# A change to a kernel

A Trainium2 kernel in raw Bass. Each change is traced through the code before it is run; then its result is given, and at the end why.

## The inputs

From the reference program:

~~~python
D_MODEL = 1024
BATCH = 1
SEQ = 512
DEPTH = 1
N_MOD = 6
EPS = 1e-6
GM_CHUNK = 128
GM_HEAD = 128
GM_GROUPS = D_MODEL // GM_HEAD
GM_WIDTH = GM_GROUPS * GM_HEAD
SSM_INNER = 2 * D_MODEL
SSM_HEAD_DIM = 64
SSM_HEADS = SSM_INNER // SSM_HEAD_DIM
SSM_GROUPS = 8
SSM_STATE = 128
SSM_CONV = 4
SSM_CHUNK = 128
CONV_DIM = SSM_INNER + 2 * SSM_GROUPS * SSM_STATE
D_FF = 4 * D_MODEL
IN_SIZES = (GM_WIDTH, GM_WIDTH, SSM_INNER, CONV_DIM, SSM_HEADS, D_MODEL, D_MODEL)
IN_WIDTH = sum(IN_SIZES)
CHUNK = 64
D_MIX = D_MODEL
D_POOL = D_MIX // 2
POOL_WINDOWS = (2, 4, 8, 16)
N_POOL_GROUPS = len(POOL_WINDOWS)
POOL_GROUP = D_POOL // N_POOL_GROUPS
D_RWKV = D_MIX - D_POOL
RWKV_HEAD = 64
N_RWKV_HEADS = D_RWKV // RWKV_HEAD
DECAY_LORA = 64
AAA_LORA = 64
D_SHIFT = 3 * D_RWKV + DECAY_LORA + AAA_LORA
D_IN = 2 * D_POOL + D_SHIFT + D_RWKV
NORM_EPS = 1e-6
GN_EPS = 64e-5
_drawn_inputs = setup_inputs
def setup_inputs(seed=0):
    out = dict(first_inputs(seed))
    for name, value in second_inputs(seed + 1).items():
        if name != "x":
            out[name + "_2"] = value
    return out
def setup_inputs(seed=0):
    import zlib
    import numpy as np
    out = dict(_drawn_inputs(seed))
    spreads = {}
    factors = {'b_mod': 2.683,
     'gm_norm_w': 8.0,
     'gm_bs': 3.859,
     'conv_b': 8.0,
     'd_skip': 5.315,
     'ssm_norm_w': 5.3,
     'pool_scale_2': 3.527,
     'a0_2': 3.133,
     'k_k_2': 6.323,
     'gn_gain_2': 3.035,
     'gn_bias_2': 7.32}
    for name, (base, spread) in spreads.items():
        noise = np.random.default_rng([zlib.crc32(name.encode()), seed]).standard_normal(out[name].shape)
        drawn = base * np.exp(spread * noise) if base else spread * noise
        out[name] = jnp.asarray(drawn.astype(out[name].dtype))
    for name, factor in factors.items():
        out[name] = (out[name] * factor).astype(out[name].dtype)
    return out
~~~

## The kernel

This version passes the check below. Parts that the changes do not touch are left out, as marked.

~~~python
from contextlib import ExitStack
import concourse.bass as bass
from concourse import mybir
F32 = mybir.dt.float32
F32R = mybir.dt.float32r
BF16 = mybir.dt.bfloat16
U8 = mybir.dt.uint8
ALU = mybir.AluOpType
ACTF = mybir.ActivationFunctionType
P = 128
EM05 = 0.6065306597126334
T = 512
NC = 4
D = 1024
KT = 8
NEG = -1.0e30
DONE = object()
# ... lines 18 to 25 left out
K7 = (0, 1, 2, 4, 5, 6, 3)
REST = 4
def build_program(nc, A, out, blocks):
# ... lines 29 to 31 left out
    def sem(name):
        return ctx.enter_context(nc.semaphore(name))
# ... lines 34 to 52 left out
    small = sb("small", [P, 64])
# ... lines 54 to 57 left out
    Hh = sb("Hh", [P, KT, T], F32R)
    Hl = sb("Hl", [P, KT, T], F32R)
    tmp = [sb(f"tmp{i}", [P, T]) for i in range(3)]
    acc = sb("acc", [P, T])
    rb = sb("rb", [P, T])
    EPS, GEPS, EPS2, warm = small[:, 0:1], small[:, 1:2], small[:, 2:3], small[:, 60:61]
# ... lines 64 to 81 left out
    sqb = region(82, *((f"sqb{i}", [P, T]) for i in range(8)))
    nrm = region(68, *((f"nrm{i}", [P, T]) for i in range(2)))
    wsT, wraw = region(74, ("wsT", [P, KT, P]), ("wraw", [P, KT, P]))
    GA, = region(82, ("GA", [P, KT, T]))
    GB, = region(32, ("GB", [P, KT, T]))
    R2h, R2l = region(48, ("R2h", [P, KT, T], F32R), ("R2l", [P, KT, T], F32R))
    YBh, YBl = region(0, ("YBh", [P, 16, T], F32R), ("YBl", [P, 16, T], F32R))
# ... lines 89 to 94 left out
    names2 = [("KR0", [P, 2, T]), ("KR1", [P, 2, T]), ("bt0", [P, T]), ("bt1", [P, T]),
              ("kt0", [P, T]), ("kt1", [P, T]), ("VT", [P, T]), ("Vn", [P, T]), ("Bn", [P, T]), ("Kn", [P, T]),
# ... lines 97 to 109 stand in the diff
    WSG, WA, WCS, WIP, WK = (Z[f"wk{i}"] for i in range(5))
    WKK, WR = acc, rb
# ... lines 112 to 114 left out
    PS = ctx.enter_context(nc.psum_tensor("PS", [P, 8, T], F32))
    BK = [PS[:, i, :] for i in range(8)]
# ... lines 117 to 119 left out
    def put(fill, tile, at, name, ap, n):
        fill.append((pr[tile][at:at + n, :], ap))
        where[name] = (tile, at)
        return at + n
    at = 0
    for name, ap, n in (("c", vec("c"), 8), ("b_mod", vec("b_mod"), 48), ("conv_b", vec("conv_b"), 32),
                        ("gm_norm_w", vec("gm_norm_w"), 8), ("ssm_norm_w", vec("ssm_norm_w"), 16),
                        ("final_norm_w", vec1("final_norm_w"), 8), ("norm_gain_2", vec("norm_gain_2"), 8)):
        at = put(fill1, 1, at, name, ap, n)
    put(fill2, 0, 0, "conv_w", A["conv_w"].rearrange("a k (n p) -> (a k n) p", p=P), 128)
    at = 0
    for name, ap, n in (("pool_scale_2", vec("pool_scale_2"), 4), ("shift_mu_2", vec("shift_mu_2"), 13),
# ... lines 132 to 136 left out
        at = put(fill2, 2, at, name, ap, n)
    rC = at
    def colr(name, m, n):
        tile, r0 = where[name]
        return (pcA, pcB, pcC)[tile][:, r0 + m:r0 + m + n]
    def col(name, m):
        return colr(name, m, 1)
# ... lines 144 to 193 left out
    s_dve, s_act, s_pool = sem("s_dve_own"), sem("s_act_own"), sem("s_pool_own")
    s_pt, s_pc = sem("s_par_turned"), sem("s_par_cols")
# ... lines 196 to 211 left out
    s_spread, s_nb, s_hfree = sem("s_spread"), sem("s_nb"), sem("s_h_free")
    s_relu, s_f2 = sem("s_relu"), sem("s_relu2")
# ... lines 214 to 221 stand in the diff
    s_id, s_gr, s_gc, s_avc, s_avd = (sem(n) for n in ("s_id", "s_gram", "s_gcopy", "s_av_act", "s_av_dve"))
# ... lines 223 to 225 left out
    s_gm, s_gmd, s_gs, s_gn = (sem(n) for n in ("s_gm", "s_gmd", "s_gs", "s_gn"))
    s_gt, s_pu, s_pg, s_pm, s_py = (sem(n) for n in ("s_gt", "s_pool_u", "s_pool_g", "s_pool_m", "s_pool_y"))
    s_xo, s_xg, s_o8 = sem("s_xo"), sem("s_xg"), sem("s_o8")
    s_ott, s_ot, s_od, s_out = sem("s_out_turned"), sem("s_ot_act"), sem("s_ot_dve"), sem("s_out")
    ring, freed_by = {}, [(s_xt0, 8)] * 3
    def turn(name, sm, value, bank=None):
        b = len(ring) % 3 if bank is None else bank
        ring[name] = (BK[b], *freed_by[b])
# ... lines 234 to 326 left out
    DT, AA, CU, NCU, EC, WE, EL, SC = (dts[:, i, :] for i in range(8))
# ... lines 328 to 396 left out
    def pool_program(pool):
# ... lines 398 to 420 left out
        own = 0
# ... lines 422 to 454 left out
            m2(pool.tensor_copy(Z["id64"][64 * i:64 * i + 64, :], ident[64 * i:64 * i + 64, 64 * i:64 * i + 64]))
# ... lines 456 to 467 left out
        mt = Z["mt"]
# ... lines 469 to 486 left out
        for m8, base, step, mult in ((M_LO, -1, -1, 1), (M_SU, -1, 1, -1), (M_U, 0, 1, -1)):
# ... lines 488 to 496 left out
    def pe_program(pe):
        side, main = [iter(())], [iter(())]
# ... lines 499 to 504 left out
        def gemm(name, xh, xl, base=None, at=(), order=None, free=False):
            bank, fs, fv = ring[name]
            pe.wait_ge(fs, fv)
            first, end = tile0[name], last_tile(name)
            for t in range(first, end):
                s = t % 3
                kt = tiles[t].shape[1]
                pe.wait_ge(s_whi, t + 1)
                pe.wait_ge(s_wlo, t + 1)
                for k in (order or range(kt)):
                    kk = (t - first) * KT + k
                    at_k = order.index(k) if order else kk
                    if base is not None:
                        pe.wait_ge(s_hi, base + at_k + 1)
                        pe.wait_ge(s_lo, base + at_k + 1)
                    pe.matmul(bank[:, :], whi[s][:, k, :], xh[:, kk, :], start=kk == 0, stop=False)
                    pe.matmul(bank[:, :], whi[s][:, k, :], xl[:, kk, :], start=False, stop=False)
                    last = pe.matmul(bank[:, :], wlo[s][:, k, :], xh[:, kk, :], start=False,
                                     stop=t == end - 1 and k == (order or range(kt))[-1])
                    if k == (order or range(kt))[-1]:
                        last.then_inc(s_tile, 1)
                    elif free:
                        last.then_inc(s_hfree, 1)
                    if k in at:
                        step()
            return bank
# ... lines 531 to 734 left out
        ALL = range(KT)
# ... lines 736 to 849 left out
        bd = Z["bd"]
# ... lines 851 to 853 left out
        def low_rank(f, q, name):
            bank, fs, fv = ring[(name, f)]
# ... lines 856 to 858 left out
        def head_sums(name, src):
            bank, fs, fv = ring[name]
            pe.wait_ge(fs, fv)
            pe.matmul(bank[:, :], bd[:, :], src[:, :], start=True, stop=True).then_inc(s_hs, 1)
        def pooled(m):
            bank, fs, fv = ring[("pm", m)]
            pe.wait_ge(fs, fv)
# ... lines 866 to 890 stand in the diff
        QUADS = [(par, h) for par in range(2) for h in range(2)]
        def rwkv(f):
            KR, bt, kt = Z[f"KR{f % 2}"], Z[f"bt{f % 2}"], Z[f"kt{f % 2}"]
            Vn, Bn, Kn, KA, QG = (Z[n] for n in ("Vn", "Bn", "Kn", "KA", "QG"))
            Ln, Xx, Tt, AU, RB, RK, Ww = (Z[n] for n in ("Ln", "Xx", "Tt", "AU", "RB", "RK", "Ww"))
            Pb, Sb, CS, Rp, I64, YT = (Z[n] for n in ("Pb", "Sb", "CS", "Rp", "id64", "YT"))
# ... lines 897 to 923 left out
            pe.wait_ge(s_shift, shiftn[("v2", f)])
            pe.wait_ge(s_gs, 2 * f)
# ... lines 926 to 997 left out
                                   start=False, stop=True)
# ... lines 999 to 1004 stand in the diff
                    pe.wait_ge(s_pe, 2 * f + 1)
# ... lines 1006 to 1019 left out
                if c == 3:
                    for j in range(4):
                        for par, h in QUADS:
# ... lines 1023 to 1028 stand in the diff
                j, par = divmod(c, 2)
                ms = pe.matmul(BK[5 + par][:, j * 64:(j + 1) * 64], Sb[:, c, :], Rp[:, c, :], start=False, stop=c >= 6,
                               skip_group_check=True)
            ms.then_inc(s_y, 1)
            yield
# ... lines 1034 to 1042 stand in the diff
        for f in range(4):
            main[0] = prep(f)
            for n, m in WINDOWS[f]:
                if (n, m) == ("k", 0):
# ... lines 1047 to 1057 stand in the diff
        t = tile0[("o8", 0)]
        s = t % 3
        pe.wait_ge(s_whi, t + 1)
        pe.wait_ge(s_wlo, t + 1)
        pe.wait_ge(s_hi, B_Y + 8)
        pe.wait_ge(s_lo, B_Y + 8)
        for m in range(6):
            bank, fs, fv = ring[("o8", m)]
            pe.wait_ge(fs, fv)
            pe.matmul(bank[:, :], whi[s][:, m, :], Hh[:, 7, :], start=True, stop=False)
            pe.matmul(bank[:, :], whi[s][:, m, :], Hl[:, 7, :], start=False, stop=False)
            last = pe.matmul(bank[:, :], wlo[s][:, m, :], Hh[:, 7, :], start=False, stop=True)
# ... lines 1070 to 1077 left out
        pe.wait_ge(s_gn, 4)
# ... lines 1079 to 1082 left out
        bank, fs, fv = ring[("sums", 3)]
# ... lines 1084 to 1094 left out
    def act_program(act):
        side, main = [iter(())], [iter(())]
# ... lines 1097 to 1192 left out
        def conv(q):
# ... lines 1194 to 1196 left out
            for k in range(KT):
# ... lines 1198 to 1202 left out
                if k == 1:
# ... lines 1204 to 1207 left out
                    act.activation(a[:, :], bank[:, :], ACTF.Identity, scale=cw(3, tile),
                                   bias=col("conv_b", tile)).then_inc(s_ca, 1)
# ... lines 1210 to 1224 left out
        def ssd(g):
            def decays(c, i):
# ... lines 1227 to 1233 left out
                for h in (2 * i, 2 * i + 1):
                    cc = c * 32 + g * 4 + h
                    e = act.activation(dec[n % 2][:, h * 128:(h + 1) * 128], BK[3][:, h * 128:(h + 1) * 128], ACTF.Exp,
                                       bias=NCU[:, cc:cc + 1])
# ... lines 1238 to 1265 left out
        main[0] = after([("z", 0), ("z", 1)], conv, gate_z)
# ... lines 1267 to 1366 left out
        act.wait_ge(s_pc, 3)
        act.activation(warm, EPS, ACTF.Sqrt).then_inc(s_act, 1)
        act.wait_ge(s_sums, 1)
        act.activation(small[:, 24:28], ring[("sums", 0)][0][:, 0:4], ACTF.Sqrt, bias=EPS,
                       scale=1.0 / D).then_inc(s_sqrt, 1)
        for m in range(KT):
# ... lines 1373 to 1375 left out
            act.activation(Hh[:, m, :], tmp[m % 3][:, :], ACTF.Identity, bias=modc[:, 24 + m:25 + m]).then_inc(s_hi, 1)
        for f in range(2):
            for m in range(16):
# ... lines 1379 to 1382 left out
                if i >= 3:
                    act.wait_ge(s_lo, B_FF + i - 2)
                else:
                    act.wait_ge(s_lo, B_H2 + 8)
# ... lines 1387 to 1390 left out
                act.activation(YBh[:, m, :], q[:, :], ACTF.Copy).then_inc(s_hi, 1)
            for m in range(KT):
                slot(("f2", 8 * f + m))
                if f == 1:
                    act.wait_ge(s_xt, 16 + m + 1)
                    for i, to in enumerate((acc, rb)):
                        scale = 1.0 if i == 0 else col("final_norm_w", m)
                        if m == 0:
                            b = to
                        else:
                            n = 2 * (m - 1) + i
                            b = tmp[n % 3]
                            act.wait_ge(s_acc, 6 + max(n - 2, 0)) if n >= 3 else act.wait_ge(s_lo, B_FF + 32)
                        act.activation(b[:, :], XT[:, m, :], ACTF.Square, scale=scale).then_inc(s_sq, 1)
        act.activation(warm, EPS, ACTF.Sqrt).then_inc(s_act, 1)
        act.wait_ge(s_x2, 1)
        act.activation(small[:, 28:32], small[:, 28:32], ACTF.Sqrt, bias=EPS2, scale=1.0 / D).then_inc(s_sqrt, 1)
# ... lines 1408 to 1413 stand in the diff
                act.wait_ge(s_tile, last_tile(("f2", 15)))
            act.activation(Hh[:, m, :], tmp[m % 3][:, :], ACTF.Copy).then_inc(s_hi, 1)
            if m == 1:
                act.wait_ge(s_spread, 3)
                act.activation(Z["YT"][:, :], ring[("spread", 2)][0][:, :], ACTF.Copy).then_inc(s_xr, 1)
        def pad_in(name):
            bank = bank_of(name)
            act.wait_ge(*pad_free(name))
# ... lines 1422 to 1446 stand in the diff
                if f > 0 and s == 0:
# ... lines 1448 to 1454 stand in the diff
                    act.activation(fx[:, 8:16], fx[:, 0:8], ACTF.Exp, scale=-L).then_inc(s_dx, 1)
                    act.wait_ge(s_cs, 3 * f + 2)
                    act.activation(fx[:, 16:24], c8(WCS[:, :])[:, :, 63], ACTF.Exp, scale=-L).then_inc(s_dx, 1)
                if s == late + 5:
                    act.activation(WIP[:, :], WCS[:, :], ACTF.Exp, scale=L).then_inc(s_dx, 1)
                if s == late + 6:
                    act.wait_ge(s_cs, 3 * f + 3)
# ... lines 1462 to 1470 stand in the diff
                if s == 16:
# ... lines 1472 to 1483 stand in the diff
            if i == 0:
                act.wait_ge(s_y, f)
            act.activation(dst, BK[7][:, :], ACTF.Copy).then_inc(s_nat, 1)
        def rwkv(f):
# ... lines 1488 to 1491 left out
            act.activation(c8(Z["Xx"][:, :]), Z["id64"][:, :].unsqueeze(1).to_broadcast([P, 8, 64]),
                           ACTF.Copy).then_inc(s_id, 1)
# ... lines 1494 to 1499 left out
            act.activation(KA[0:64, :, :, 1, :], BK[5][0:64, :].rearrange("p (j h v) -> p j h v", j=4, h=2),
                           ACTF.Copy).then_inc(s_avc, 1)
            act.wait_ge(s_nt, 4 * f + 2)
            act.activation(KA[:, :, :, 0, :], BK[7][:, :].rearrange("p (j h k) -> p j h k", j=4, h=2),
                           ACTF.Copy).then_inc(s_nat, 1)
            yield
# ... lines 1506 to 1513 stand in the diff
                act.activation(Z["Tt"][:, :].rearrange("p (a t) -> p a t", a=2), PS[:, 5:7, 0:256],
                               ACTF.Copy).then_inc(s_ww, 1)
# ... lines 1516 to 1521 left out
            act.activation(QG[0:64, :, :, :, :].rearrange("p h j a t -> p h (j a t)"), PS[0:64, 3:5, :],
                           ACTF.Copy).then_inc(s_qa, 1)
# ... lines 1524 to 1526 left out
            for h in range(2):
                hs = slice(64 * h, 64 * h + 64)
                e = act.activation(Pb[hs, :, hs].rearrange("p (j a) t -> p a j t", a=2), pair(3)[hs, :, :, :], ACTF.Copy)
# ... lines 1530 to 1535 stand in the diff
                    for h in range(2):
                        hs = slice(64 * h, 64 * h + 64)
                        e = act.activation(Sb[hs, 1:5, hs], CS[hs, 1:5, :], ACTF.Copy)
# ... lines 1539 to 1541 left out
            for h in range(2):
# ... lines 1543 to 1548 stand in the diff
                act.wait_ge(s_x2, 9)
# ... lines 1550 to 1559 stand in the diff
        for f in range(4):
            main[0] = prep(f)
            for n, m in WINDOWS[f]:
                tile_steps((n + "2", m), KT)
            drain()
# ... lines 1565 to 1576 stand in the diff
        y_hi(7)
        slot(("o8", 0))
        for m in range(KT):
            act.wait_ge(s_xo, 6 + m + 1)
            if m == 0:
                act.activation(acc[:, :], XT[:, 0, :], ACTF.Square).then_inc(s_sq, 1)
            else:
                if m >= 4:
                    act.wait_ge(s_acc, 18 + m - 3)
                act.activation(tmp[m % 3][:, :], XT[:, m, :], ACTF.Square).then_inc(s_sq, 1)
            act.wait_ge(s_sq, 24 + m + 1)
            act.activation(XT[:, m, :], XT[:, m, :], ACTF.Copy, scale=col("final_gain_2", m)).then_inc(s_xg, 1)
        act.activation(warm, EPS, ACTF.Sqrt).then_inc(s_act, 1)
        act.wait_ge(s_sums, 4)
        act.activation(small[:, 24:28], ring[("sums", 3)][0][:, 0:4], ACTF.Sqrt, bias=EPS,
                       scale=1.0 / D).then_inc(s_sqrt, 1)
        act.wait_ge(s_rstd, 5)
        for c in range(NC):
            act.wait_ge(s_ott, c + 1)
            act.activation(OT[:, c, 0:512], BK[3 + c][:, :], ACTF.Copy, scale=small[:, 24 + c:25 + c]).then_inc(s_ot, 1)
    def dve_program(v):
        side, main = [iter(())], [iter(())]
        nown = 0
        def own(ins):
            nonlocal nown
            ins.then_inc(s_dve, 1)
            nown += 1
# ... lines 1604 to 1626 left out
        def split_lo(dst, src, hi):
            return v.tensor_tensor(dst, src, hi.bitcast(F32), ALU.subtract)
# ... lines 1629 to 1852 left out
        def tile_steps(name, n, at=4):
# ... lines 1854 to 1863 left out
        main[0] = after([("z", 0), ("z", 1)], conv, gate_z)
# ... lines 1865 to 1972 left out
        def norm_splits(n, scale, bias):
            bank = ring[("spread", n)][0]
            v.wait_ge(s_spread, n + 1)
            for m in range(KT + 1):
# ... lines 1977 to 1982 left out
                if m > 0:
                    j = m - 1
                    v.wait_ge(s_hi, (B_H2, B_H3)[n] + j + 1)
                    if bias is None:
                        split_lo(Hl[:, j, :], tmp[j % 3][:, :], Hh[:, j, :]).then_inc(s_lo, 1)
                    else:
                        v.scalar_tensor_tensor(out=Hl[:, j, :], in0=tmp[j % 3][:, :], scalar=bias(j),
                                               in1=Hh[:, j, :].bitcast(F32), op0=ALU.add,
                                               op1=ALU.subtract).then_inc(s_lo, 1)
        v.wait_ge(s_sqrt, 1)
        v.reciprocal(small[:, 24:28], small[:, 24:28]).then_inc(s_rstd, 1)
        v.wait_ge(s_xt, 8)
        norm_splits(0, lambda m: opc[:, 8 + m:9 + m], lambda m: modc[:, 24 + m:25 + m])
        for f in range(2):
            for m in range(16):
# ... lines 1998 to 2002 left out
                v.wait_ge(s_hi, B_FF + i + 1)
                split_lo(YBl[:, m, :], q[:, :], YBh[:, m, :]).then_inc(s_lo, 1)
            for m in range(KT):
                slot(("f2", 8 * f + m))
                bank = bank_of(("f2", 8 * f + m))
                v.scalar_tensor_tensor(out=XT[:, m, :], in0=bank[:, :], scalar=modc[:, 40 + m:41 + m], in1=XT[:, m, :],
                                       op0=ALU.mult, op1=ALU.add).then_inc(s_xt, 1)
# ... lines 2010 to 2013 left out
        sc4 = lambda i: small[:, 24 + 4 * i:28 + 4 * i]
        own(v.tensor_tensor(opc[:, 0:8], colr("final_norm_w", 0, 8), colr("norm_gain_2", 0, 8), ALU.mult))
        v.wait_ge(s_dve, nown)
        v.wait_ge(s_sums, 2)
        v.tensor_copy(sc4(1), ring[("sums", 1)][0][:, 0:4]).then_inc(s_rstd, 1)
        v.wait_ge(s_rstd, 2)
        v.wait_ge(s_sums, 3)
        v.scalar_tensor_tensor(out=sc4(1), in0=sc4(1), scalar=1e-6, in1=ring[("sums", 2)][0][:, 0:4], op0=ALU.mult,
                               op1=ALU.add).then_inc(s_x2, 1)
        v.wait_ge(s_sqrt, 2)
        v.reciprocal(sc4(1), sc4(1)).then_inc(s_rstd, 1)
        v.wait_ge(s_sqrt, 3)
        v.reciprocal(sc4(0), sc4(0)).then_inc(s_rstd, 1)
        v.wait_ge(s_xt, 24)
        norm_splits(1, lambda m: opc[:, m:m + 1], None)
        def x_scaled(m):
# ... lines 2030 to 2036 stand in the diff
            v.wait_ge(s_pad, padn[name])
            if shiftn[name] > 1:
                v.wait_ge(s_shift, shiftn[name] - 1)
            own(v.tensor_tensor(d[:, :], b[:, 15:T + 15], b[:, 16:], ALU.subtract))
            v.wait_ge(s_dve, nown)
            v.scalar_tensor_tensor(out=dst[:, :], in0=d[:, :], scalar=col("shift_mu_2", tile), in1=b[:, 16:],
                                   op0=ALU.mult, op1=ALU.add).then_inc(s_shift, 1)
        def prep(f):
# ... lines 2045 to 2051 stand in the diff
                if s == late + 2:
# ... lines 2053 to 2058 stand in the diff
                    v.tensor_copy(fx[:, 0:8], fy[:, :, 31]).then_inc(s_cs, 1)
                    v.wait_ge(s_cs, 3 * f + 1)
                    v.tensor_tensor(fy, fy, fx[:, 0:8].unsqueeze(2).to_broadcast([P, 8, 64]), ALU.subtract).then_inc(s_cs, 1)
                if s == late + 4:
                    v.wait_ge(s_cs, 3 * f + 2)
                    v.tensor_tensor(WSG[:, :], WCS[:, :], WSG[:, :], ALU.subtract).then_inc(s_cs, 1)
# ... lines 2065 to 2143 stand in the diff
        def rwkv(f):
# ... lines 2145 to 2150 stand in the diff
            v.wait_ge(s_id, f + 1)
            v.wait_ge(s_m2, N_MSK)
            v.wait_ge(s_y, f)
            own(masked(Xx, MX[0], grams[:, :, :, 0, :]))
# ... lines 2155 to 2173 stand in the diff
                yield
            v.wait_ge(s_q, f + 1)
# ... lines 2176 to 2180 left out
            v.tensor_tensor(CS[:, 1:9, :].rearrange("p (j a) t -> p a j t", a=2), pair(5),
                            fx[:, 24:32].rearrange("p (j a) -> p a j", a=2).unsqueeze(3).to_broadcast([P, 2, 4, 64]),
# ... lines 2183 to 2188 stand in the diff
                v.scalar_tensor_tensor(out=CS[:, c + 1, :], in0=BK[7][:, 0:64], scalar=fx[:, 24 + c:25 + c],
                                       in1=CS[:, c + 1, :], op0=ALU.mult, op1=ALU.add).then_inc(s_sc, 1)
                if c == 2:
                    v.wait_ge(s_p, 3 * f + 3)
                    v.tensor_tensor(Z["Rp"][:, :, :].rearrange("p (j a) t -> p a j t", a=2), pair(3),
# ... lines 2194 to 2218 stand in the diff
        def pool_sum(m, i):
            b, *others = pool_pads(m)
            src = b if i == 0 else others[(i - 1) % 2]
            n = 1 << i
            if i == 0:
                v.wait_ge(s_pad, padn[("ua2", m)])
                v.wait_ge(s_shift, shiftn[("v2", min(m + 1, 3))])
            else:
                v.wait_ge(s_dve, nown)
            own(v.tensor_tensor(others[i % 2][:, 16:], src[:, 16:], src[:, 16 - n:T + 16 - n], ALU.add))
        def pool_mean(m):
            b, *others = pool_pads(m)
            src, n, q = others[m % 2], 2 << m, WKK
            v.wait_ge(s_dve, nown)
# ... lines 2233 to 2236 left out
            v.wait_ge(s_dve, nown)
            own(v.tensor_tensor(q[:, 0:n - 1], src[:, 16:16 + n - 1], Z["rc"][:, 0:n - 1], ALU.mult))
            v.wait_ge(s_dve, nown)
            v.tensor_tensor(q[:, 0:n - 1], q[:, 0:n - 1], b[:, 16:16 + n - 1], ALU.subtract).then_inc(s_pu, 1)
        def pool_y(m):
# ... lines 2242 to 2248 stand in the diff
            for n, m in WINDOWS[f]:
                tile_steps((n + "2", m), KT)
# ... lines 2251 to 2262 stand in the diff
            v.wait_ge(s_x2, m + 2)
            v.tensor_tensor(XT[:, m, :], XT[:, m, :], bank[:, :], ALU.add).then_inc(s_xo, 1)
        drain()
        y_lo(7, 7)
        slot(("o8", 0))
        for m in range(KT):
            if m < 6:
# ... lines 2270 to 2273 left out
                bank = ring[("o8", m)][0]
# ... lines 2275 to 2277 left out
            v.tensor_tensor(XT[:, m, :], XT[:, m, :], bank[:, :], ALU.add).then_inc(s_xo, 1)
# ... lines 2279 to 2281 left out
        v.reciprocal(small[:, 24:28], small[:, 24:28]).then_inc(s_rstd, 1)
# ... lines 2283 to 2318 left out
~~~

## The check

Each version is built for the chip and then run in the instruction-level simulator with its race detector on. The run must end, and the outputs must be finite and agree with the reference within bounds. A version can fail by a data race, a semaphore race, a deadlock, NaN or inf, wrong values, a read of memory that it has not written, or a refusal by the build. The simulator fills memory that was never written with NaN and refuses most reads of bytes that still belong to an earlier tile.

## Change 1, to the kernel above

~~~diff
--- before.py
+++ after.py
@@ -97,13 +97,13 @@
               ("KA", [P, 4, 2, 2, 64]), ("QG", [P, 2, 4, 2, 64]), ("Rp", [P, 8, 64])]
     names2 += [(n, [P, T]) for n in ("Xx", "Tt", "Ww")]
     names2 += [(f"wk{i}", [P, T]) for i in range(5)]
-    names2 += [("Y", [P, KT, T]), ("YT", [P, T]), ("GT", [P, T]), ("BO0", [P, T]), ("BO1", [P, T])]
+    names2 += [("Y", [P, KT, T]), ("YT", [P, T]), ("GQ", [P, T]), ("BO0", [P, T]), ("BO1", [P, T])]
     names2 += [("LR", [P, T]), ("WU", [P, T]), ("PW", [P, T])]
     names2 += [("Pb", [P, 8, P]), ("Sb", [P, 8, P]), ("CS", [P, 9, 64])]
     names2 += [(n, [P, T]) for n in ("Ln", "AU", "RB", "RK")]
     names2 += [(f"pad{i}", [P, T + 16]) for i in range(3)]
     names2 += [("bd", [P, P]), ("fx0", [P, 32]), ("fx1", [P, 32]),
-               ("rc", [P, 16]), ("omka", [P, 4]), ("mt", [P, P]), ("id64", [P, 64]), ("rs", [P, T])]
+               ("rc", [P, 16]), ("omka", [P, 4]), ("kah", [P, 4]), ("hwa", [P, 8]), ("mt", [P, P]), ("id64", [P, 64]), ("rs", [P, T])]
     names2 += [(f"msk{i}", [P, 64], U8) for i in range(9)]
     Z = {n[0]: t for n, t in zip(names2, region(0, *names2))}
     Y = Z["Y"]
@@ -214,8 +214,9 @@
     s_hi, s_lo = sem("s_split_hi"), sem("s_split_lo")
     B_YA, B_B2, B_B1, B_MX, B_H2, B_FF, B_H3, B_Y = 8, 16, 24, 32, 40, 48, 80, 88
     s_m2, s_xr, s_x2 = sem("s_masks"), sem("s_x_row"), sem("s_x2")
-    s_pad, s_shift, s_lr = sem("s_pad"), sem("s_shift"), s_act
+    s_pad, s_shift, s_lr = sem("s_pad"), sem("s_shift"), sem("s_lr_tanh")
     s_dw, s_sgm, s_cs, s_dx, s_ip = sem("s_dw"), sem("s_sigm"), sem("s_cs"), sem("s_decay_exp"), sem("s_fx")
+    s_half = sem("s_half_cols")
     s_kk, s_kq, s_hs, s_ks, s_keys = sem("s_kk"), sem("s_kq"), sem("s_hsum"), sem("s_ksqrt"), sem("s_keys")
     s_rec, s_bo = sem("s_rec"), sem("s_bonus")
     s_nt, s_nat = sem("s_nt"), sem("s_nat")
@@ -866,25 +867,25 @@
             pe.wait_ge(s_pu, m + 1)
             pe.matmul(bank[:, :], Z["PW"][:, m * 128:(m + 1) * 128], WKK[:, :], start=True, stop=True).then_inc(s_pm, 1)
         def prep(f):
-            late = 10 if f == 0 else 0
+            late, apart = (10, 2) if f == 0 else (0, 4)
             for s in range(8 * len(WINDOWS[f])):
                 if s == late:
                     if f == 0:
                         pe.wait_ge(s_par2, N_W2)
-                        pe.wait_ge(s_lr, 3)
+                        pe.wait_ge(s_lr, 1)
                     low_rank(f, 0, "dw")
-                if s == late + 2:
+                if s == late + apart:
                     low_rank(f, 64, "da")
-                if s == (13 if f else 18):
+                if s == (15 if f else 14):
                     pe.wait_ge(s_kq, f + 1)
                     pe.wait_ge(s_m2, N_BD)
                     head_sums(("hk", f), tmp[1])
-                if s == (31 if f else 39):
+                if s == (33 if f else 37):
                     pe.wait_ge(s_rec, f + 1)
                     head_sums(("hv", f), WR)
                 if s == 8 and f > 1:
                     pooled(f - 2)
-                if s == 50:
+                if f == 3 and s == 44:
                     pooled(2)
                 yield
         HALF = [slice(0, 64), slice(64, 128)]
@@ -999,6 +1000,8 @@
             ms.then_inc(s_p, 1)
             yield
             yield
+            if f in (1, 2):
+                yield
             for c in range(1, 7):
                 if c == 1:
                     pe.wait_ge(s_pv, f + 1)
@@ -1023,6 +1026,7 @@
                             pe.matmul(BK[5 + par][HALF[h], j * 64:(j + 1) * 64], QG[HALF[par], h, j, 1, :],
                                       mat(RB, par, h, j), start=False, stop=False, skip_group_check=True)
                 yield
+            yield
             pe.wait_ge(s_sb, 2 * f + 2)
             pe.wait_ge(s_pe, 2 * f + 2)
             for c in range(1, 8):
@@ -1034,9 +1038,10 @@
             pe.wait_ge(s_yc, f + 1)
             pe.matmul(BK[7][:, :], bd[:, :], YT[:, :], start=True, stop=True).then_inc(s_gm, 1)
             yield
+            yield
             pe.wait_ge(s_gs, 2 * f + 1)
             pe.wait_ge(s_gmd, f + 1)
-            pe.matmul(BK[7][:, :], bd[:, :], Ww[:, :], start=True, stop=True).then_inc(s_gm, 1)
+            pe.matmul(BK[7][:, :], bd[:, :], Z["GQ"][:, :], start=True, stop=True).then_inc(s_gm, 1)
             yield
             yield
         gemm_two((("lr", 0), ("k2", 0)), Hh, Hl, B_H3)
@@ -1047,11 +1052,14 @@
                     for _ in ALL:
                         step()
                 else:
-                    gemm((n + "2", m), Hh, Hl, None, ALL)
+                    gemm((n + "2", m), Hh, Hl, None, ALL, free=(n, m) == ("ga", 3))
             drain()
             side[0] = rwkv(f)
         step()
-        pooled(3)
+        def last_pooled():
+            yield
+            pooled(3)
+        main[0] = last_pooled()
         for m in range(6):
             gemm(("o7", m), Hh, Hl, B_Y, ALL, K7)
         drain()
@@ -1408,6 +1416,7 @@
         act.wait_ge(s_sums, 2)
         act.activation(small[:, 24:28], ring[("sums", 1)][0][:, 0:4], ACTF.Sqrt, bias=EPS,
                        scale=1.0 / D).then_inc(s_sqrt, 1)
+        act.activation(small[:, 61:62], EPS, ACTF.Tanh)
         for m in range(KT):
             act.wait_ge(s_nb, 8 + m + 1)
             if m == 0:
@@ -1422,25 +1431,29 @@
             act.activation(pad_of(name)[:, 16:], bank[:, :], ACTF.Copy).then_inc(s_pad, 1)
         def gate_a(m):
             bank = bank_of(("ga2", m))
-            act.wait_ge(s_py, m)
-            act.activation(tmp[2][:, :], bank[:, :], ACTF.Silu).then_inc(s_pg, 1)
+            act.activation(Y[:, m, :], bank[:, :], ACTF.Silu).then_inc(s_pg, 1)
         def gate_b(m):
             bank = bank_of(("gb2", m))
-            act.wait_ge(s_gn, m)
-            act.activation(Z["GT"][:, :], bank[:, :], ACTF.Silu).then_inc(s_gt, 1)
+            act.activation(Y[:, 4 + m, :], bank[:, :], ACTF.Silu).then_inc(s_gt, 1)
         L = EM05
+        def y_hi(m):
+            act.wait_ge(s_py, m + 1) if m < 4 else act.wait_ge(s_gn, m - 3)
+            if m not in (3, 6, 7):
+                act.wait_ge(s_hfree, 7 + m + 1)
+            act.activation(Hh[:, m, :], Y[:, m, :], ACTF.Copy).then_inc(s_hi, 1)
         def low_rank(f, i):
             act.wait_ge(s_dw, 2 * f + i + 1)
             act.wait_ge(s_rec, f)
-            act.wait_ge(s_pc, 6)
-            act.activation((WSG, WA)[i][:, :], ring[(("dw", "da")[i], f)][0][:, :], ACTF.Sigmoid,
-                           bias=col(("w0_2", "a0_2")[i], f)).then_inc(s_sgm, 1)
+            act.wait_ge(s_half, 1)
+            act.activation((WSG, WA)[i][:, :], ring[(("dw", "da")[i], f)][0][:, :], ACTF.Tanh,
+                           bias=Z["hwa"][:, 4 * i + f:4 * i + f + 1], scale=0.5).then_inc(s_sgm, 1)
         def prep(f):
             fx = Z[f"fx{f % 2}"]
             late = 4 if f == 0 else 0
             for s in range(8 * len(WINDOWS[f])):
                 if f == 0 and s == 0:
                     pad_in(("lr", 0))
+                    pad_in(("k2", 0))
                 if f == 0 and s == 2:
                     act.wait_ge(s_shift, 1)
                     act.activation(Z["LR"][0:64, :], Z["LR"][0:64, :], ACTF.Tanh).then_inc(s_lr, 1)
@@ -1448,7 +1461,7 @@
                     pad_in(("ua2", f - 1))
                 if s == late + 1:
                     low_rank(f, 0)
-                if s == late + 3:
+                if s == (7 if f == 0 else 5):
                     low_rank(f, 1)
                 if s == late + 4:
                     act.wait_ge(s_cs, 3 * f + 1)
@@ -1462,9 +1475,9 @@
                     act.wait_ge(s_dx, 5 * f + 3)
                     act.activation(WCS[:, :], WCS[:, :], ACTF.Exp, scale=-L).then_inc(s_dx, 1)
                     act.activation(WSG[:, :], WSG[:, :], ACTF.Exp, scale=-L).then_inc(s_dx, 1)
-                if s == (8 if f else 3):
+                if s == 8 and f > 0:
                     pad_in(("k2", f))
-                if s == 12:
+                if s == (13 if f else 6):
                     act.wait_ge(s_kk, f + 1)
                     act.wait_ge(s_keys, f)
                     act.activation(tmp[1][:, :], WKK[:, :], ACTF.Square).then_inc(s_kq, 1)
@@ -1472,12 +1485,16 @@
                     pad_in(("r2", f))
                 if s == 24:
                     pad_in(("v2", f))
-                if f > 0 and s == 32:
+                if f > 0 and s == 38:
                     gate_a(f - 1)
-                if s == (32 if f == 0 else 46):
+                if s == (32 if f == 0 else 41):
                     gate_b(f)
                 if f == 3 and s == 48:
                     pad_in(("ua2", 3))
+                if f == 3 and s >= 49:
+                    at = {49: 0, 50: 1, 51: 2, 53: 3, 54: 4}.get(s)
+                    if at is not None:
+                        y_hi(K7[at])
                 yield
         def natural(f, i, dst):
             act.wait_ge(s_nt, 4 * f + i + 1)
@@ -1506,8 +1523,6 @@
             for q in range(1, 6):
                 n = 5 * f + q
                 act.wait_ge(s_lw, 2 * n - 1)
-                if q == 1:
-                    act.wait_ge(s_gn, f)
                 act.activation(Z["Ww"][:, :].rearrange("p (a t) -> p a t", a=2), PS[:, 3:5, 0:256],
                                ACTF.Copy).then_inc(s_ww, 1)
                 act.wait_ge(s_lw, 2 * n)
@@ -1530,6 +1545,8 @@
             e.then_inc(s_pv, 1)
             yield
             yield
+            if f in (1, 2):
+                yield
             for c in range(1, 7):
                 if c == 4:
                     act.wait_ge(s_sc, 6 * f + 3)
@@ -1543,6 +1560,7 @@
                 hs = slice(64 * h, 64 * h + 64)
                 e = act.activation(Sb[hs, 5:8, hs], CS[hs, 5:8, :], ACTF.Copy)
             e.then_inc(s_sb, 1)
+            yield
             act.wait_ge(s_y, f + 1)
             act.wait_ge(s_gn, f)
             if f == 0:
@@ -1550,10 +1568,13 @@
             act.activation(Z["YT"][:, :].rearrange("p (j a t) -> p a j t", j=4, a=2), pair(5), ACTF.Copy).then_inc(s_yc, 1)
             yield
             act.wait_ge(s_gmd, f + 1)
-            act.activation(Z["Ww"][:, :], Z["YT"][:, :], ACTF.Square).then_inc(s_gs, 1)
-            yield
+            act.activation(Z["GQ"][:, :], Z["YT"][:, :], ACTF.Square).then_inc(s_gs, 1)
+            yield
+            yield
+            for i in range(4 if f == 0 else 0):
+                yield
             act.wait_ge(s_gm, 2 * f + 2)
-            act.activation(Z["Ww"][:, :], BK[7][:, :], ACTF.Sqrt, bias=GEPS, scale=1.0 / 64).then_inc(s_gs, 1)
+            act.activation(Z["GQ"][:, :], BK[7][:, :], ACTF.Sqrt, bias=GEPS, scale=1.0 / 64).then_inc(s_gs, 1)
             yield
             yield
         slot(("lr", 0))
@@ -1565,12 +1586,9 @@
             side[0] = rwkv(f)
         gate_a(3)
         step()
-        def y_hi(m):
-            act.wait_ge(s_py, m + 1) if m < 4 else act.wait_ge(s_gn, m - 3)
-            act.activation(Hh[:, m, :], Y[:, m, :], ACTF.Copy).then_inc(s_hi, 1)
         act.wait_ge(s_tile, last_tile(("ga2", 3)))
-        for m in K7:
-            y_hi(m)
+        y_hi(6)
+        y_hi(3)
         for m in range(6):
             tile_steps(("o7", m), 7)
         drain()
@@ -2030,7 +2048,10 @@
             v.wait_ge(s_xr, 1)
             v.scalar_tensor_tensor(out=XT[:, m, :], in0=XT[:, m, :], scalar=col("final_norm_w", m), in1=Z["YT"][:, :],
                                    op0=ALU.mult, op1=ALU.mult).then_inc(s_x2, 1)
-        own(v.tensor_scalar(Z["omka"][:, :], colr("k_a_2", 0, 4), -1.0, 1.0, ALU.mult, ALU.add))
+        own(v.tensor_scalar(Z["omka"][:, :], colr("k_a_2", 0, 4), -0.5, 1.0, ALU.mult, ALU.add))
+        own(v.tensor_scalar(Z["kah"][:, :], colr("k_a_2", 0, 4), 0.5, None, ALU.mult))
+        own(v.tensor_scalar(Z["hwa"][:, 0:4], colr("w0_2", 0, 4), 0.5, None, ALU.mult))
+        v.tensor_scalar(Z["hwa"][:, 4:8], colr("a0_2", 0, 4), 0.5, None, ALU.mult).then_inc(s_half, 1)
         v.wait_ge(s_m2, N_C0)
         def shift(name, tile, dst):
             b, d = pad_of(name), tmp[0]
@@ -2045,7 +2066,7 @@
             fx, fy = Z[f"fx{f % 2}"], c8(WCS[:, :])
             KR, bt, kt = Z[f"KR{f % 2}"], Z[f"bt{f % 2}"], Z[f"kt{f % 2}"]
             q = tmp[1]
-            late = 4 if f == 0 else 0
+            late, o = (4, 0) if f == 0 else (0, 2)
             for s in range(8 * len(WINDOWS[f])):
                 if f == 0 and s == 0:
                     shift(("lr", 0), 12, Z["LR"])
@@ -2053,6 +2074,8 @@
                     v.wait_ge(s_sgm, 2 * f + 1)
                     if f == 0:
                         v.wait_ge(s_m2, N_C0)
+                    own(v.tensor_scalar(WSG[:, :], WSG[:, :], 0.5, 0.5, ALU.mult, ALU.add))
+                    v.wait_ge(s_dve, nown)
                     own(v.tensor_tensor_scan(WCS[:, :], Z["rs"][:, :], WSG[:, :], 0.0, ALU.mult, ALU.add))
                 if s == late + 3:
                     v.wait_ge(s_dve, nown)
@@ -2065,79 +2088,83 @@
                 if s == late + 8:
                     v.wait_ge(s_dx, 5 * f + 2)
                     v.tensor_tensor(fx[:, 24:31], fx[:, 16:23], fx[:, 9:16], ALU.mult).then_inc(s_ip, 1)
-                if s == 10:
+                if s == (10 if f else 1):
                     shift(("k2", f), 4 + f, WK)
-                if s == 11:
+                if s == (11 if f else 2):
                     v.wait_ge(s_shift, shiftn[("k2", f)])
                     if f >= 2:
                         v.wait_ge(s_pm, f - 1)
                     v.tensor_scalar(WKK[:, :], WK[:, :], col("k_k_2", f), None, ALU.mult).then_inc(s_kk, 1)
-                if s == 14:
+                if s == (16 if f else 10):
                     v.wait_ge(s_hs, 2 * f + 1)
-                    v.tensor_scalar(q[:, :], ring[("hk", f)][0][:, :], 1e-24, None, ALU.max).then_inc(s_ks, 1)
+                    v.tensor_scalar(q[:, :], ring[("hk", f)][0][:, :], 1e-24, 2.0, ALU.max, ALU.mult).then_inc(s_ks, 1)
                     v.wait_ge(s_ks, f + 1)
-                if 15 <= s < 19:
-                    qs = slice((s - 15) * 128, (s - 14) * 128)
+                at = 17 if f else 11
+                if at <= s < at + 4:
+                    qs = slice((s - at) * 128, (s - at + 1) * 128)
                     own(v.reciprocal(q[:, qs], q[:, qs]))
-                if s == 19:
+                if s == 19 + o:
                     v.wait_ge(s_dx, 5 * f + 5)
                     own(v.scalar_tensor_tensor(out=KR[:, 0, :], in0=WKK[:, :], scalar=-1.0, in1=WSG[:, :],
                                                op0=ALU.mult, op1=ALU.mult))
-                if s == 20:
+                if s == 20 + o:
                     v.wait_ge(s_sgm, 2 * f + 2)
                     v.wait_ge(s_dve, nown)
-                    own(v.tensor_tensor(WKK[:, :], WKK[:, :], WA[:, :], ALU.mult))
-                if s == 21:
+                    own(v.scalar_tensor_tensor(out=WKK[:, :], in0=WA[:, :], scalar=1.0, in1=WKK[:, :], op0=ALU.add,
+                                               op1=ALU.mult))
+                if s == 21 + o:
                     v.wait_ge(s_dve, nown)
                     own(v.tensor_tensor(WKK[:, :], WKK[:, :], q[:, :], ALU.mult))
-                if s == 22:
+                if s == 22 + o:
                     v.wait_ge(s_dve, nown)
                     own(v.tensor_tensor(bt[:, :], WKK[:, :], WIP[:, :], ALU.mult))
-                if s == 23:
+                if s == 23 + o:
                     v.wait_ge(s_dve, nown)
-                    own(v.tensor_scalar(q[:, :], WA[:, :], col("k_a_2", f), Z["omka"][:, f:f + 1], ALU.mult, ALU.add))
-                if s == 24:
+                    own(v.tensor_scalar(q[:, :], WA[:, :], Z["kah"][:, f:f + 1], Z["omka"][:, f:f + 1], ALU.mult, ALU.add))
+                if s == 24 + o:
                     v.wait_ge(s_dve, nown)
                     own(v.tensor_tensor(WK[:, :], WK[:, :], q[:, :], ALU.mult))
-                if s == 25:
+                if s == 25 + o:
                     v.wait_ge(s_dve, nown)
                     v.tensor_tensor(kt[:, :], WK[:, :], WIP[:, :], ALU.mult).then_inc(s_keys, 1)
-                if s == 26:
+                if s == 26 + o:
                     shift(("r2", f), f, WR)
-                if s == 28:
+                if s == 28 + o:
                     v.wait_ge(s_shift, shiftn[("r2", f)])
                     v.wait_ge(s_keys, f + 1)
                     own(v.tensor_tensor(KR[:, 1, :], WR[:, :], WCS[:, :], ALU.mult))
-                if s == 29:
+                if s == 29 + o:
                     v.wait_ge(s_dve, nown)
                     v.scalar_tensor_tensor(out=WR[:, :], in0=WR[:, :], scalar=col("r_k_2", f), in1=WK[:, :],
                                            op0=ALU.mult, op1=ALU.mult).then_inc(s_rec, 1)
-                if s == 30:
+                if s == 30 + o:
                     if f > 0:
                         v.wait_ge(s_nt, 4 * f - 3)
                     shift(("v2", f), 8 + f, Z["VT"])
-                if s == (33 if f else 39):
+                if s == (35 if f else 39):
                     v.wait_ge(s_hs, 2 * f + 2)
                     v.wait_ge(s_shift, shiftn[("v2", f)])
                     v.tensor_tensor(Z[f"BO{f % 2}"][:, :], Z["VT"][:, :], ring[("hv", f)][0][:, :],
                                     ALU.mult).then_inc(s_bo, 1)
-                if f == 0 and 34 <= s < 38:
-                    x_scaled(s - 34)
-                if f == 1 and s in (0, 1, 5, 6):
-                    x_scaled(4 + (0, 1, 5, 6).index(s))
+                if f == 1 and s in (5, 6, 7, 8, 9, 12, 13, 14):
+                    x_scaled((5, 6, 7, 8, 9, 12, 13, 14).index(s))
                 if f > 0:
-                    if 34 <= s < 34 + f:
-                        pool_sum(f - 1, s - 34)
-                    if s == 39:
+                    if 36 <= s < 36 + f:
+                        pool_sum(f - 1, s - 36)
+                    if s == 41:
                         pool_mean(f - 1)
                 if s == 12 and f > 1:
                     pool_y(f - 2)
-                if s == 53:
+                if f == 3 and s == 46:
                     pool_y(2)
                 if f == 3 and s >= 49 and s < 53:
                     pool_sum(3, s - 49)
                 if f == 3 and s == 54:
                     pool_mean(3)
+                if f == 3 and s >= 50:
+                    at = {50: 0, 51: 1, 52: 2, 54: 3, 55: 4}.get(s)
+                    if at is not None:
+                        y_lo(K7[at], at)
                 yield
         def masked(dst, mask, src):
             return v.copy_predicated(two(dst[:, :]), mask[:, :].unsqueeze(1).unsqueeze(1).to_broadcast([P, 2, 4, 64]), src)
@@ -2145,6 +2172,7 @@
             fx, KR, KA, QG, CS = Z[f"fx{f % 2}"], Z[f"KR{f % 2}"], Z["KA"], Z["QG"], Z["CS"]
             Xx, YT = Z["Xx"], Z["YT"]
             grams = PS[:, 3:5, :].rearrange("p h (j a t) -> p h j a t", j=4, a=2)
+            tail = norm_end(f - 1) if f in (1, 2) else iter(())
             for i in range(REST if f == 0 else 0):
                 yield
             v.wait_ge(s_gr, 4 * f + 1)
@@ -2155,19 +2183,25 @@
             masked(Z["RB"], M_U, grams[:, :, :, 1, :]).then_inc(s_gc, 1)
             v.wait_ge(s_gr, 4 * f + 2)
             masked(Z["Ln"], M_LO, pair(5)).then_inc(s_gc, 1)
-            for i in range(3):
-                yield
+            yield
+            next(tail, DONE)
+            yield
+            next(tail, DONE)
+            yield
             v.wait_ge(s_gr, 4 * f + 3)
             own(masked(Z["AU"], M_SU, grams[:, :, :, 0, :]))
             masked(Z["RK"], M_U, grams[:, :, :, 1, :]).then_inc(s_gc, 1)
-            for i in range(2):
-                yield
+            yield
+            next(tail, DONE)
+            yield
             v.wait_ge(s_gr, 4 * f + 4)
             v.tensor_copy(KA[64:128, :, :, 1, :], BK[6][64:128, :].rearrange("p (j h v) -> p j h v", j=4,
                                                                              h=2)).then_inc(s_avd, 1)
             yield
             for q in range(1, 6):
-                yield
+                next(tail, DONE)
+                yield
+                next(tail, DONE)
                 yield
                 v.wait_ge(s_lx, 5 * f + q)
                 masked(Xx, MX[q], pair(3)).then_inc(s_xx, 1)
@@ -2183,6 +2217,8 @@
                             ALU.mult).then_inc(s_pe, 1)
             yield
             yield
+            if f in (1, 2):
+                yield
             for c in range(1, 7):
                 v.wait_ge(s_s, 6 * f + c)
                 v.wait_ge(s_pe, 2 * f + 1)
@@ -2194,25 +2230,39 @@
                                     KR[:, 1, :].rearrange("p (j a t) -> p a j t", j=4, a=2), ALU.add).then_inc(s_pe, 1)
                 yield
             yield
+            yield
             v.wait_ge(s_gm, 2 * f + 1)
             v.wait_ge(s_yc, f + 1)
             v.scalar_tensor_tensor(out=YT[:, :], in0=BK[7][:, :], scalar=-1.0 / 64, in1=YT[:, :], op0=ALU.mult,
                                    op1=ALU.add).then_inc(s_gmd, 1)
             yield
             yield
-            q = Z["Ww"]
+            if f == 2:
+                yield
+                for _ in norm_end(f):
+                    yield
+            if f == 3:
+                for _ in norm_end(f):
+                    pass
+        def norm_end(f):
+            q, YT = Z["GQ"], Z["YT"]
             v.wait_ge(s_gs, 2 * f + 2)
-            own(v.reciprocal(q[:, :], q[:, :]))
+            for i in range(4):
+                qs = slice(i * 128, (i + 1) * 128)
+                own(v.reciprocal(q[:, qs], q[:, qs]))
+                yield
             v.wait_ge(s_dve, nown)
             own(v.scalar_tensor_tensor(out=YT[:, :], in0=YT[:, :], scalar=col("gn_gain_2", f), in1=q[:, :],
                                        op0=ALU.mult, op1=ALU.mult))
+            yield
             v.wait_ge(s_dve, nown)
             v.wait_ge(s_bo, f + 1)
             own(v.scalar_tensor_tensor(out=YT[:, :], in0=YT[:, :], scalar=col("gn_bias_2", f), in1=Z[f"BO{f % 2}"][:, :],
                                        op0=ALU.add, op1=ALU.add))
+            yield
             v.wait_ge(s_dve, nown)
             v.wait_ge(s_gt, f + 1)
-            v.tensor_tensor(Y[:, 4 + f, :], YT[:, :], Z["GT"][:, :], ALU.mult).then_inc(s_gn, 1)
+            v.tensor_tensor(Y[:, 4 + f, :], YT[:, :], Y[:, 4 + f, :], ALU.mult).then_inc(s_gn, 1)
             yield
         def pool_pads(m):
             return (Z["pad2"], Z["pad0"], Z["pad1"])
@@ -2242,7 +2292,10 @@
             v.wait_ge(s_pm, m + 1)
             v.wait_ge(s_pg, m + 1)
             v.scalar_tensor_tensor(out=Y[:, m, :], in0=ring[("pm", m)][0][:, :], scalar=col("pool_scale_2", m),
-                                   in1=tmp[2][:, :], op0=ALU.mult, op1=ALU.mult).then_inc(s_py, 1)
+                                   in1=Y[:, m, :], op0=ALU.mult, op1=ALU.mult).then_inc(s_py, 1)
+        def y_lo(m, at):
+            v.wait_ge(s_hi, B_Y + at + 1)
+            split_lo(Hl[:, m, :], Y[:, m, :], Hh[:, m, :]).then_inc(s_lo, 1)
         slot(("lr", 0))
         for f in range(4):
             main[0] = prep(f)
@@ -2251,12 +2304,9 @@
             drain()
             side[0] = rwkv(f)
         step()
+        y_lo(6, 5)
         pool_y(3)
-        def y_lo(m, at):
-            v.wait_ge(s_hi, B_Y + at + 1)
-            split_lo(Hl[:, m, :], Y[:, m, :], Hh[:, m, :]).then_inc(s_lo, 1)
-        for at, m in enumerate(K7):
-            y_lo(m, at)
+        y_lo(3, 6)
         for m in range(6):
             tile_steps(("o7", m), 7)
             bank = bank_of(("o7", m))
~~~

### Trace

1. Hunks in diff order.
 - Region names: `GT` becomes `GQ`; `kah` [P,4] and `hwa` [P,8] are added.
 - Semaphores: `s_lr` is no longer `s_act`; `s_half` is new.
 - PE prep: `low_rank(f, 64, "da")`, `hk`, `hv` and `pooled(2)` move; `s_lr` waits for 1.
 - PE rwkv: extra yields; the second `gm` reads `GQ`. `ga 3` gets `free=True`; `pooled(3)` goes into the o7 gemm.
 - ACT: a Tanh into small[61]; gates write into `Y`; `y_hi` moves into prep(3) on `s_hfree`; Sigmoid becomes Tanh; the `k2` pad and `kq` move; the `s_gn` wait before `Ww` goes.
 - DVE: constants are halved, `WSG` is rescaled, `x_scaled` moves, `norm_end` is split out and deferred, `y_lo` moves.

2. Arithmetic of the Tanh form. sigmoid(z+w) = 0.5 + 0.5·tanh(0.5z + 0.5w). The activation has `scale=0.5` and bias `hwa`, which is 0.5·w0 at columns 0..3 and 0.5·a0 at 4..7; index `4 * i + f` agrees. For decay, DVE rescales `WSG` by 0.5, 0.5 before the scan. `WA` stays raw th. `WKK` takes (th + 1), twice the wanted a, and `q` is the reciprocal of max(h, 1e-24)·2, so the factors cancel. The key factor was a·k_a + (1 − k_a) and is now th·0.5k_a + (1 − 0.5k_a): `kah` and `omka` = −0.5k_a + 1 agree. The values are preserved.

3. Who writes `hwa` and `kah` before the first read? DVE writes both before prep. `s_half` rides on the last write, columns 4..7; columns 0..3 were written earlier on the same engine, and the Trainium skill calls the VectorE queue strict FIFO. `kah` is read at s = 23 for f = 0, after `v.wait_ge(s_dve, nown)`. The w0 and a0 columns are read beside `k_a_2`, already read there; the lines placing these columns are left out.

4. `s_lr`: one increment, LR's tanh at ACT s = 2; PE waits for 1. The old 3 was two warm Sqrts plus this one. Any `s_act` wait beyond the two warms would be in omitted lines; none is printed.

5. Space: the two new tensors hold 16 + 32 = 48 bytes per partition. The region's own bound is not printed.

6. f = 0 ordering, tested for a cycle. ACT s=0 pads `lr` and `k2`; DVE s=1 shifts k2, s=2 makes `WKK`; ACT s=5 waits for PE's dw (step 10), s=6 squares into tmp[1], s=7 waits for da (step 12). PE step 14 waits `s_kq` 1, given by ACT s=6. DVE s=10 waits `s_hs` 1 from PE 14. No link runs backwards. Pad and shift order stays lr, k2, so the counts 1 and 2 hold. DVE overwrites tmp[1] only after `s_hs`.

7. For f ≥ 1: DVE kk at 11, ACT 13, PE 15, DVE 16, reciprocals 17 to 20, `KR` at 21, then everything is two later. `hv` on PE at 33 precedes its use at DVE 35. `hv` now comes after the next tile has begun, but each bank is taken after `pe.wait_ge(fs, fv)` on the name's own predecessor in that bank, so a delay of two steps leaves the bank ordering intact. The ring's list is left out.

8. `pooled(2)`: DVE pool_mean(2) at 41, PE 44, pool_y(2) at 46. pool_mean(3) at 54 rewrites `WKK` only after pool_y(2) waited `s_pm` 3. Closed.

9. Gates in `Y`. gate_b(m) writes slot 4+m, gate_a(m) slot m; each slot has one writer before DVE multiplies in place after `s_gt` m+1 or `s_pg` m+1. Could `Y` still overlay `YBl`? `Y` begins 50 KiB into the region and `YBl` covers 32..64 KiB, so yes; ACT has waited `last_tile(("f2", 15))` before this phase, which orders the PE reads.

10. Deferred `norm_end(f-1)`. It has seven yields; rwkv(1) and rwkv(2) give 2 + 1 + 5·2 = 13 `next` calls, so it ends around q = 2. ACT's YT rewrite waits `s_gn` ≥ f, which that tail supplies. norm_end(2) runs at the end of rwkv(2), norm_end(3) at the end of rwkv(3), so `s_gn` reaches 4. `BO{(f-1)%2}`: prep(f+1) rewrites the same buffer at s = 35, while the tail reads it far earlier, and `norm_end` then waits `s_dve` past that read.

11. `GQ` and `Ww`. ACT's Square into `GQ` comes after `s_gn` f, so DVE's previous reads are over; PE reads after `s_gs` 2f+1; Sqrt overwrites after `s_gm` 2f+2. `Ww` lost its `s_gn` wait: its previous readers are PE products, and `s_lw` 2n−1 for the new f is raised by later PE matmuls, which the skill says complete in program order.

12. x_scaled reads YT at f = 1, s = 5..14, while rwkv(0) runs. ACT's first YT rewrite waits `s_x2` 9 = 1 + 8, the eighth x_scaled. DVE's step 14 needs nothing after that rewrite. The order closes.

13. `y_hi` in prep(3): m = 0, 1, 2, 4, 5 wait `s_hfree` 7+m+1 = 8, 9, 10, 12, 13. The `ga 3` gemm increments after k = 0..6, on the third matmul of k, so both Hh[k] and Hl[k] reads are done. The offset 7 fits one earlier free gemm of eight k; that call is unprinted. At s = 54, m = 5 needs PE k = 5 (step 53) and `s_gn` 2, from norm_end(1). No wait on a later step.

14. `s_hi` order: K7 = 0, 1, 2, 4, 5 in prep, then 6 and 3. `y_lo` uses at = 0..4, then 5 and 6, matching. y_hi(3) needs `s_py` 4, so pool_y(3), so pooled(3). PE runs it on the second step of the first o7 gemm, after k = 1; k = 3 is last in K7. PE waits nothing of its own making.

15. The end of f = 3: counting past the c loop, PE gm1 is at L+2 and gm2 at L+4, ACT Square L+2 and Sqrt L+4, DVE gmd L+2 and norm_end L+4. Each wait looks to the same or an earlier step, and the o7 banks consumed by then are two tiles back.

16. Forecast: no fault follows from the printed lines. The riskiest new access is the early overwrite of Hh and Hl under the `ga 3` gemm, closed by `act.wait_ge(s_hfree, 7 + m + 1)` and, for Hl, the `s_hi` wait. The residual doubt lies in the omitted ring order and region bound. A pass is expected.

Verdict before the run: it passes the check (chance of passing: 80 in 100).

### Result

The version passed the check. It also gave the right result on a Trainium2 chip.

## Why change 1 passed

A near version deadlocked:

~~~text
DeadlockException: Deadlock detected!
simulate(): machine quiescent with 5 timeline(s) still parked — deadlock:
  Core 0: DVE waits for ACT, ACT waits for DVE.
  Core 0: DVE is stuck at I-17060 (TensorTensor, kernel.py:1646): s_split_hi (Sem194) is 90 and must be >= 91. ACT I-14099 (Activation, kernel.py:1443) would add 1, but comes 1 instruction after I-14098, where ACT is stuck; 6 more instructions would add to it.
  Core 0: ACT is stuck at I-14098 (EventSemaphore, just before kernel.py:1443): s_pool_y (Sem245) is 2 and must be >= 3. DVE I-17066 (TensorScalarPtr, kernel.py:2294) would add 1, but comes 4 instructions after I-17060, where DVE is stuck; 1 more instruction would add to it.
[cut]
~~~

From that version to this one:

~~~diff
--- before.py
+++ after.py
@@ -886,5 +886,5 @@
                 if s == 8 and f > 1:
                     pooled(f - 2)
-                if s == 50:
+                if f == 3 and s == 44:
                     pooled(2)
                 yield
@@ -1493,5 +1493,5 @@
                     pad_in(("ua2", 3))
                 if f == 3 and s >= 49:
-                    at = {49: 0, 50: 1, 51: 2, 53: 3, 54: 4, 55: 5}.get(s)
+                    at = {49: 0, 50: 1, 51: 2, 53: 3, 54: 4}.get(s)
                     if at is not None:
                         y_hi(K7[at])
@@ -2156,5 +2156,5 @@
                 if s == 12 and f > 1:
                     pool_y(f - 2)
-                if s == 53:
+                if f == 3 and s == 46:
                     pool_y(2)
                 if f == 3 and s >= 49 and s < 53:
~~~

The easiest place to break is `y_hi` and `y_lo` moving into `prep(3)`. Since `K7` starts 0, 1, 2, 4, 5, ACT at s = 51 runs `y_hi(2)`, which waits `s_py` for 3, and DVE at s = 52 runs `y_lo(2, 2)`, which waits `s_hi` for 88 + 2 + 1 = 91. Only `pool_y(2)` gives the third `s_py`, on DVE itself. So `pool_y(2)` must come before `y_lo(2, 2)` in the DVE program.

Here `if f == 3 and s == 46:` puts it there. Its inputs are earlier too: `pool_mean(2)` at 41, `gate_a(2)` at 38, and `pooled(2)` on PE at 44.

In the near version DVE ran `pool_y(2)` at s = 53, behind `y_lo(2, 2)`. The message shows that pair: DVE at I-17060 sees `s_split_hi` at 90 and needs 91; ACT at I-14098 sees `s_pool_y` at 2 and needs 3; the missing increment, I-17066, stands 4 instructions behind I-17060 in DVE's own program. PE's `pooled(2)` at 50 moved to 44 so that the product is issued ahead of DVE's new slot; that move alone was not run. The deciding rule, read from the code and confirmed by the message, is that an instruction behind a blocked one in an engine's in-order program cannot release it.

The trace in hindsight. Steps 8 and 13 decided it, but only together, and the trace never joined them. Step 8 recounts the chain 41, 44, 46; step 13 tests m = 5's `s_gn` 2 and asserts "No wait on a later step" without trying m = 2, whose `s_py` 3 comes from `pool_y(2)` at 46, before ACT's 51. The assertion is true; the riskiest case went untraced. Step 16 named the Hh and Hl overwrite as riskiest, while the near version broke on the `s_py` and `s_hi` cycle. Steps 4, 5, 7, 13 and 15 leaned on left-out lines: other `s_act` waits, the region's bound, the ring order and the earlier `free` gemm. The pass settles these doubts for this build.

To carry over. When paired work on two engines is moved into numbered steps, list for each item the step of the producer behind its wait, and check that the producer does not stand later on an engine already blocked by the pair.
